# A change to a kernel

A Trainium2 kernel in raw Bass. Each change is traced through the code before it is run; then its result is given, and at the end why.

## The inputs

From the reference program:

~~~python
D_MODEL = 1024
BATCH = 1
SEQ = 256
DEPTH = 2
DEC_BATCH = 8
DEC_SEQ = 8
PAST_LEN = 1024
PAGE_SIZE = 128
N_A = DEPTH // 2
N_B = DEPTH - N_A
HEAD_DIM = 64
H_A = D_MODEL // HEAD_DIM
H_B = D_MODEL // HEAD_DIM
D_FF = ((8 * D_MODEL // 3 + 255) // 256) * 256
LORA_W = 64
LORA_A = 64
LORA_V = 32
LORA_G = 128
ATTN_BLOCK = 128
RMS_EPS = 1e-6
LNX_EPS = 64e-5
kernel_name = 'rwkv7_fox_yoco_macaron_step'
~~~

The reference program's inputs, by name, type and shape:

~~~text
x_prompt: float32 [1, 256, 1024]
x_sample: float32 [8, 8, 1024]
cache_k: float32 [80, 128, 16, 64]
cache_v: float32 [80, 128, 16, 64]
cache_logf: float32 [80, 128, 16]
state_wkv: float32 [1, 8, 16, 64, 64]
state_shift: float32 [1, 8, 1024]
page_table: int32 [8, 8]
ffn_norm: float32 [2, 2, 1024]
ffn_w_in: float32 [2, 2, 1024, 5632]
ffn_w_out: float32 [2, 2, 2816, 1024]
mix_norm: float32 [2, 1024]
rw_mu: float32 [1, 6, 1024]
rw_w_rkv: float32 [1, 3, 1024, 1024]
rw_w0: float32 [1, 1024]
rw_w1: float32 [1, 1024, 64]
rw_w2: float32 [1, 64, 1024]
rw_a0: float32 [1, 1024]
rw_a1: float32 [1, 1024, 64]
rw_a2: float32 [1, 64, 1024]
rw_v0: float32 [0, 1024]
rw_v1: float32 [0, 1024, 32]
rw_v2: float32 [0, 32, 1024]
rw_g1: float32 [1, 1024, 128]
rw_g2: float32 [1, 128, 1024]
rw_k_k: float32 [1, 1024]
rw_k_a: float32 [1, 1024]
rw_r_k: float32 [1, 16, 64]
rw_lnx_w: float32 [1, 1024]
rw_lnx_b: float32 [1, 1024]
rw_w_o: float32 [1, 1024, 1024]
kv_norm: float32 [1024]
w_kv: float32 [1024, 2048]
k_norm: float32 [64]
w_f: float32 [1024, 16]
b_f: float32 [16]
fox_w_q: float32 [1, 1024, 1024]
fox_q_norm: float32 [1, 64]
fox_w_o: float32 [1, 1024, 1024]
~~~

## The kernel

This version passes the check below. Parts that the changes do not touch are left out, as marked.

~~~python
from contextlib import ExitStack
import numpy as np
import concourse.bass as bass
from concourse import mybir
P = 128
D = 1024
DT = D // P
TP, BS, TS = 256, 8, 64
T = TP + TS
QS = TS // BS
H, HD = 16, 64
HP = H // 2
FF = 2816
FT = FF // P
PAST, PAGE = 1024, 128
PAGES = PAST // PAGE
C = 64
CHUNKS = T // C
RMS_EPS, LNX_EPS = 1e-6, 64e-5
SLAB = 2048
SLOTS = 4
# ... lines 22 to 28 left out
AX = mybir.AxisListType
PARAMS = ["ffn_norm", "mix_norm", "rw_mu", "rw_w0", "rw_a0", "rw_k_k", "rw_k_a", "rw_r_k",
          "rw_lnx_w", "rw_lnx_b", "kv_norm"]
PARAM_ROWS = {"ffn_norm": 4, "mix_norm": 2, "rw_mu": 6}
def plan_tiles():
    first, owner = {}, []
    def add(name, n, who="d"):
        first[name] = len(owner)
        owner.extend(who * n if len(who) == 1 else who)
# ... lines 38 to 121 left out
    add("k_rep", DT)
    add("v_tok", 6, "a")
# ... lines 124 to 138 stand in the diff
    return first, owner
def plan_slabs():
    slabs, first_slab, low_rank, count = [], {}, {}, [0] * SLOTS
    def take(slot, pieces=1):
# ... lines 143 to 145 left out
        first_slab[name] = len(slabs)
        for slot in slots:
# ... lines 148 to 174 left out
    same = (head[:, None] == head[None, :])
# ... lines 176 to 204 left out
    part, hd = i % C // H, i % H
# ... lines 206 to 208 left out
    sums = np.zeros((P, 38))
# ... lines 210 to 214 left out
    at, out = {}, []
    n = 0
    for name, a in m.items():
        at[name] = (n, n + a.shape[1])
# ... lines 219 to 221 left out
def build(nc, A, O):
    first, owner = plan_tiles()
    def tl(name, m):
        return first[name] + m if name in first else first[f"{name}.{m // 2}"] + m % 2
    at, const_np = const_arrays()
    N_CONST = const_np.shape[1]
    freed = {"d": [0], "a": [0]}
# ... lines 229 to 231 left out
    row_of, rows = {}, 0
# ... lines 233 to 237 left out
    slabs, first_slab, low_rank = plan_slabs()
# ... lines 239 to 241 left out
    with ExitStack() as ctx:
        def sb(name, shape, dt=F32):
            return ctx.enter_context(nc.sbuf_tensor(name, shape, dt))
        sems = {}
        def S(name):
            if name not in sems:
                sems[name] = ctx.enter_context(nc.semaphore(name))
            return sems[name]
        TW = DT * T
        h_f = sb("h", [P, TW])
        with nc.sbuf_tensor("xn", [P, TW], F32) as xn_f, nc.sbuf_tensor("ring", [P, 3, 2 * SLAB], F32) as ring, \
                nc.sbuf_tensor("arena", [P, 11 * TW], F32) as arena, nc.sbuf_tensor("extra", [P, 2048], F32) as extra:
# ... lines 254 to 261 left out
        s_pr = [sb("root", [P, 3 * P]), sb("rs", [P, 3 * P])]
        root, rs = (x[:, 0:T] for x in s_pr)
        pt_sb = sb("pt_sb", [1, BS * PAGES], I32)
        ps = ctx.enter_context(nc.psum_tensor("ps", [P, 8, 512], F32))
# ... lines 266 to 274 left out
        def K(name):
            return const[:, at[name][0]:at[name][1]]
        def prm(name, m, row=0):
            r = row_of[name] + row * DT + m
            return par[:, r // P, r % P:r % P + 1]
        ident, ones, pair = K("ident"), K("ones"), K("pair")
# ... lines 281 to 285 left out
        eps, eps_ln, b_f = sm(1), sm(1), sm(1)
# ... lines 287 to 295 left out
        hn_scale = sm(2)
        rms_col = sm(3)
        group = sm(4)
        o_kT = 2 * FT * T
        o_v, o_xh = o_kT + TW, o_kT + TW + 3 * D
# ... lines 301 to 306 left out
        xn_hi, xn_lo = feat(arena_r[:, o_xh:o_xh + TW]), feat(xn_r[:, :])
# ... lines 308 to 313 left out
        tile_done = S("tile_done")
        dve_freed = S("dve_freed_bank")
        act_freed = S("act_freed_bank")
        def bank(t, n=512, rows_=P):
            return ps[0:rows_, t % 8, 0:n]
        w_in = A["ffn_w_in"].rearrange("l s k m -> (l s) k m")
        w_out = A["ffn_w_out"].rearrange("l s k m -> (l s) k m")
        def cols(w, k0, k1, c0, n):
            return w[k0 * P:k1 * P, c0:c0 + n].rearrange("(k p) m -> p k m", p=P)
        def slot_(slot, r=False):
# ... lines 324 to 326 left out
        def slab(slot, k, n=256):
            return slot_(slot)[:, 0:k * n].rearrange("p (k m) -> p k m", k=k)
        def part(s, hi):
            slot, k, _ = slabs[s]
            return slot_(slot, True)[:, hi * SLAB:hi * SLAB + k * 256].rearrange("p (k m) -> p k m", k=k)
        def raw(s):
            return slab(slabs[s][0], slabs[s][1])
# ... lines 334 to 353 left out
        Z_ = sb("Z", [P, 512])[:, :].rearrange("p (m c) -> p m c", m=HP)
# ... lines 355 to 372 left out
        halves_of = [slice(0, HD), slice(HD, P)]
# ... lines 374 to 387 left out
        kT, k_raw = feat(arena[:, o_kT:o_kT + TW]), A_(2)
# ... lines 389 to 391 left out
        q_f = feat(arena[:, o_q:o_q + TW])
        q_sq = feat(arena[:, o_q + TW:o_q + 2 * TW])
# ... lines 394 to 398 left out
        def v_page(j):
            return arena[:, j * D:(j + 1) * D]
# ... lines 401 to 413 stand in the diff
        mask_new = arena[:, o7 + 7360:o7 + 7872].rearrange("p (b k) -> p b k", b=BS)
        o_sum = arena[:, o7 + 7872:o7 + 7936]
        o_own = arena[:, o7 + 8000:o7 + 8256].rearrange("p (g d) -> p g d", g=4)
        s_new, sst = extra[:, 0:64], extra[:, 320:336]
# ... lines 418 to 423 stand in the diff
        head_pick = extra_r[:, 608:608 + H]
        FIRST_CONST = at["ones"][1]
# ... lines 426 to 431 left out
        SCORES = [[(out_bank + 2 * j + n) % 8 for n in range(2)] for j in range(2)]
# ... lines 433 to 440 left out
        def _(sp):
            free_at = [None] * SLOTS
            def load(slot, pieces, frees):
                if free_at[slot]:
                    sp.wait_ge(*free_at[slot])
                for dst, src in pieces:
                    sp.dma_start(dst, src).then_inc(S(f"slab{slot}"), 16)
                free_at[slot] = frees
            def free_after(s, sem, value):
                free_at[slabs[s][0]] = (sem, value)
            def load_slab(s, src):
                load(slabs[s][0], [(raw(s), src)], None)
# ... lines 453 to 464 left out
            def load_ffn(n, between=None, G=None):
# ... lines 466 to 474 stand in the diff
                    for j in range(4):
                        sp.wait_ge(tile_done, i * 8 + (base - 8 + 2 * j + 2))
                        src = w[:, bass.ds(i * 512 + (j // 2 * 256 + j % 2 * FF), 256)]
                        slot = slabs[s0 + j][0]
                        sp.dma_start(slab(slot, DT), src.rearrange("(k p) m -> p k m", p=P)
                                     ).then_inc(S(f"slab{slot}"), 16)
# ... lines 481 to 497 left out
                            group_page(G + 16 + 3 * mp + s3)
# ... lines 499 to 505 stand in the diff
                sp.dma_start(const[:, FIRST_CONST:], A["const"][:, FIRST_CONST:]).then_inc(S("consts_in"), 16)
                sp.dma_start(arena[0:BS, 6 * TW:6 * TW + D], A["state_shift"][0]).then_inc(S("shift_in"), 16)
                sp.dma_start(w_f, A["w_f"].rearrange("(k p) n -> p k n", p=P)).then_inc(S("wf_in"), 16)
                sp.dma_start(b_f[0:H, :], A["b_f"].rearrange("(h a) -> h a", a=1)).then_inc(S("wf_in"), 16)
                sp.dma_start(pt_sb[:, :], A["page_table"].rearrange("(a b) n -> a (b n)", a=1)).then_inc(S("pt_in"), 16)
# ... lines 511 to 548 left out
            def load_k(b, j):
                G = b * PAGES + j
                if G >= K_BUFFERS:
                    sp.wait_ge(S("page_turned"), G - K_BUFFERS + 1)
                sp.dma_start(k_page(b, j), k_grouped[G].rearrange("g (u f) x -> (g u) (f x)", f=4)
                             ).then_inc(k_page_in(b, j)[0], 16)
            def load_v(b, j):
                if b:
                    sp.wait_ge(S("v_page_free"), (b - 1) * PAGES + j + 1)
# ... lines 558 to 575 stand in the diff
                load_slab(s, cols(dense["fo"], 0, DT, 256 * q, 256))
                free_after(s, tile_done, first["fo"] + 2 * q + 2)
# ... lines 578 to 592 stand in the diff
                t, g, j = first["y"] + i, i % 3, i // 3
                sp.wait_ge(*((act_freed, freed["a"][t + 1]) if i % 2 else (dve_freed, freed["d"][t + 1])))
# ... lines 595 to 597 left out
            sp.wait_ge(S("y_stored"), 96)
        @block.tensor
        def _(pe):
            def begin(t):
                if t >= 8:
                    who = owner[t - 8]
                    pe.wait_ge({"d": dve_freed, "a": act_freed}[who], freed[who][t - 7])
            def end(mm):
                mm.then_inc(tile_done, 1)
            def split(s):
                pe.wait_ge(S("w_lo"), s + 1)
            def mm3(out, s, k, mt, x_hi, x_lo, first_, last):
                cs = slice(mt * P, (mt + 1) * P)
# ... lines 611 to 613 left out
            def dve_done(t):
                pe.wait_ge(dve_freed, freed["d"][t + 1])
# ... lines 616 to 622 left out
            def gemm(name, x_hi, x_lo, ready=None, norm_name=None, parts=range(4)):
                for q in parts:
# ... lines 625 to 629 left out
                    for k, mt in order:
                        if k == 0:
                            begin(t + mt)
                        if ready and q == mt == 0:
                            if norm_name and k == DT - 1:
                                norm(norm_name)
                            pe.wait_ge(ready[0], ready[1] + k + 1)
                        mm = mm3(bank(t + mt, T), s, k, mt, x_hi[:, k, :], x_lo[:, k, :], k == 0, k == DT - 1)
                        if k == DT - 1:
# ... lines 639 to 649 stand in the diff
                        if stop and k == DT - 1 and j == mt == 0:
                            norm("ffn0")
                        mm = pe.matmul(ps[:, (base + mt) % 8, 0:T], part(j, s_hi)[:, k, mt * P:(mt + 1) * P], x[:, k, :],
                                       start=start and k == 0, stop=stop and k == DT - 1)
                        if stop and k == DT - 1:
# ... lines 655 to 664 stand in the diff
                one_pass(1, 1, low)
                pe.wait_ge(S("w_lo"), 2)
                one_pass(1, 0, high, stop=True)
            def ffn(n):
                name = f"ffn{n}"
                base, s0 = first[f"up{n}"], first_slab[f"up{n}"]
# ... lines 671 to 709 left out
                for mp in range(4):
                    for s3 in range(3):
# ... lines 712 to 714 left out
                        for mt in range(2):
# ... lines 716 to 723 left out
                            if s3 == 2:
                                end(mm)
# ... lines 726 to 737 stand in the diff
                t = first["x"] + m
                end(pe.transpose(ps[:, t % 8, TP:T], xt[0:TS, 2, m * P:(m + 1) * P], ident[0:TS, 0:TS]))
# ... lines 740 to 742 left out
            pe.wait_ge(S("squares"), norms.index("mix0") + 1)
# ... lines 744 to 798 left out
            def head_totals(name, src, ready, parts=1, ms=range(DT)):
                t, n = first[name], T // parts
                if 0 in ms:
                    begin(t)
                for m in ms:
                    pe.wait_ge(ready, m + 1)
                    g = m % 4 * 32
                    for j in range(parts):
                        c0 = 6 - m // 4 * 2 - 4 * j
                        mm = pe.matmul(ps[g:g + 32, t % 8, 0:n], K("sums")[:, c0:c0 + 32], src[:, m, j * n:j * n + n],
                                       start=(m < 4 and j == 0), stop=(m >= 4 and j == parts - 1))
                if DT - 1 in ms:
                    end(mm)
# ... lines 812 to 862 left out
            def mmul(out, lhsT, rhs, start=True, stop=True):
                return pe.matmul(out, lhsT, rhs, start=start, stop=stop)
# ... lines 865 to 1131 left out
            for e, src in enumerate((LF, FT_)):
                for g, n in ((0, P), (1, P), (2, TS)):
                    mm = pe.transpose(ps[0:n, t % 8, (3 * e + g) * H:(3 * e + g + 1) * H],
# ... lines 1135 to 1146 stand in the diff
            t = first["nf_rep"]
            begin(t)
            end(mmul(bank(t, TP), K("fsel")[0:H, :], FT_[:, 0:TP]))
            gemm("q", xn_hi, xn_lo, xn_ready("mix1"), "mix1")
            def head_groups(name, src):
                t = first[name]
                begin(t)
                out = bank(t).rearrange("p (c x t) -> p c x t", c=2, x=4)
                for x in range(4):
                    for g in range(4):
                        r = slice(32 * g, 32 * g + 32)
                        mm = mmul(out[r, :, x, :], ident[:, 32 * x:32 * x + 32], src[:, 2 * g:2 * g + 2, TP:T])
                end(mm)
            def turn_probabilities(b):
                for half in range(2):
                    pe.wait_ge(S("p_row"), b * 3 + half + 1)
                    if b:
                        pe.wait_ge(S("pT_ready"), 3 * b - 2 + half)
                    for m in range(4):
                        c = (4 * half + m) * P
                        mm = pe.transpose(ps[:, P_TURNED[half], m * P:(m + 1) * P], p_row[:, c:c + P], ident)
# ... lines 1168 to 1177 stand in the diff
                if e:
                    pe.wait_ge(S("fox_scored"), hd)
                elif m:
# ... lines 1181 to 1186 stand in the diff
                pe.matmul(ps[:, FOX, 0:P], q_f[pr, m, 0:P], kT[pr, m, 0:P], start=False, stop=False,
                          skip_group_check=True)
                pe.matmul(ps[:, FOX, P:3 * P], q_f[pr, m, P:2 * P], kT[pr, m, 0:2 * P], start=False, stop=True,
                          skip_group_check=True).then_inc(S("fox_scores"), 1)
# ... lines 1191 to 1209 left out
            def unit_scores(b, u):
# ... lines 1211 to 1218 left out
                bk, c0 = SCORES[b % 2][u // 2], u % 2 * 256
# ... lines 1220 to 1231 left out
                mm.then_inc(S("unit_scored"), 1)
            def own_scores(b):
# ... lines 1234 to 1239 stand in the diff
                        mm = mmul(ps[32 * c:32 * c + 32, OWN, 0:TS], q_cur[b % 2][:, x * 32:x * 32 + 32],
                                  kT[:, x, TP:T], e == 0, e == 1)
                mm.then_inc(S("s_done"), 1)
            def page_outputs(b, j):
# ... lines 1244 to 1254 left out
                mm.then_inc(S("v_page_free") if j < PAGES else S("outputs_done"), 1)
            def turn_output(b):
                pe.wait_ge(S("o_sum"), b + 1)
                pe.wait_ge(S("p_row"), b * 3 + 1)
# ... lines 1259 to 1277 stand in the diff
                    fox_turn(2 * b)
                unit_scores(b, 3)
# ... lines 1280 to 1323 left out
        def _(act):
            def filled(t):
                act.wait_ge(tile_done, t + 1)
            def hi(s):
                slot, k, value = slabs[s]
                act.wait_ge(S(f"slab{slot}"), value)
                act.activation(part(s, 1), raw(s), ACT.Copy).then_inc(S("w_hi"), 1)
# ... lines 1331 to 1345 left out
            def root_mean(name):
                t = first["norm_" + name]
                filled(t)
                act.activation(root[:, :], bank(t, T), ACT.Sqrt, bias=eps, scale=1.0 / D).then_inc(act_freed, 1)
# ... lines 1350 to 1355 left out
            def ffn(n):
                base, s0 = first[f"up{n}"], first_slab[f"up{n}"]
                d0 = freed["d"][base]
                def ups(i):
                    for j in range(4):
                        slot, _, value = slabs[s0 + j + 2]
# ... lines 1362 to 1389 left out
                for mp in range(4):
# ... lines 1391 to 1394 left out
                    if n < 3:
                        for m in (2 * mp, 2 * mp + 1):
                            next_input(("mix0", "kv", "mix1")[n], f"down{n}", m)
                        if n == 0 and mp == 2:
# ... lines 1399 to 1409 stand in the diff
            ffn(0)
            t = first["norm_mix0"]
            filled(t)
            act.activation(rms_col, bank(t, 3), ACT.Sqrt, bias=eps, scale=1.0 / D).then_inc(act_freed, 1)
# ... lines 1414 to 1608 left out
            def head_roots(name, src_name, src, dst, sq_sem, norm_name, ahead=4, out=None, before_root=None):
# ... lines 1610 to 1621 left out
                act.activation(to, bank(first[name], to.shape[1]), ACT.Sqrt, bias=eps,
                               scale=1.0 / HD).then_inc(act_freed, 1)
# ... lines 1624 to 1630 left out
            for g, n in ((0, P), (1, P), (2, TS)):
                for j in range(2):
                    t = first["v_tok"] + 2 * g + j
                    filled(t)
                    act.activation(v_tok[0:n, g, j * 512:(j + 1) * 512], bank(t, 512, n), ACT.Copy).then_inc(act_freed, 1)
            act.wait_ge(S("k_stored"), 48)
            ffn(2)
            def own_columns(name, dst):
# ... lines 1639 to 1645 stand in the diff
                               bias=sst[:, 4:5], accum_out=sst[:, 11 + g:12 + g]).then_inc(S("p_row"), 1)
            def own_exp(b):
                act.activation(p_row[:, PAST:PAST + TS], s_new, ACT.Exp,
                               bias=sst[:, 4:5], accum_out=sst[:, 13:14]).then_inc(S("p_row"), 1)
# ... lines 1650 to 1680 left out
            def past_forget(b, half):
                if b:
                    act.wait_ge(S("unit_scored"), 4 * b if half else 4 * b - 2)
                elif not half:
                    act.wait_ge(dve_freed, freed["d"][first["q"] + DT])
                    act.wait_ge(S("nF_ready"), 1)
                nf = nfk[:, b, 4 * half:4 * half + 4, :].rearrange("p j h -> p (j h)")
                act.activation(nfk_rep[:, 512 * half:512 * half + 512].rearrange("p (n q) -> p n q", q=QS),
# ... lines 1689 to 1695 stand in the diff
                    page_exp(b - 1, 0)
# ... lines 1697 to 1731 left out
        def _(dve):
            steps = [0]
            def link(ins):
                steps[0] += 1
                ins.then_inc(S("dve_step"), 1)
                dve.wait_ge(S("dve_step"), steps[0])
            def filled(t):
                dve.wait_ge(tile_done, t + 1)
            def free(ins, n=1):
                ins.then_inc(dve_freed, n)
            TT, TS_, STT, CP = dve.tensor_tensor, dve.tensor_scalar, dve.scalar_tensor_tensor, dve.tensor_copy
            def low(out, x, high):
                return TT(out, x, high.bitcast(F32), ALU.subtract)
            def lo(s):
                dve.wait_ge(S("w_hi"), s + 1)
                low(part(s, 0), raw(s), part(s, 1)).then_inc(S("w_lo"), 1)
            def inverse_root(name):
                t = first["norm_" + name]
                dve.wait_ge(act_freed, freed["a"][t + 1])
                link(dve.reciprocal(rs[:, :], root[:, :]))
            def low_input(name, m):
                dve.wait_ge(S("xn_hi"), split_norms.index(name) * DT + m + 1)
                STT(x_lo[name][:, m, :], h[:, m, :], prm(gain[name][0], m, gain[name][1]),
                    x_hi[name][:, m, :].bitcast(F32), ALU.mult, ALU.subtract).then_inc(S("xn_split"), 1)
# ... lines 1756 to 1766 left out
                    dve.sem_inc(S("squares"), 1)
# ... lines 1768 to 1783 left out
            def ffn(n):
# ... lines 1785 to 1845 left out
                if following in gain:
                    low_input(following, DT - 2)
                    low_input(following, DT - 1)
# ... lines 1849 to 1866 stand in the diff
            ffn(0)
# ... lines 1868 to 1895 left out
            def head_rn(name, root_, rn):
                dve.wait_ge(act_freed, freed["a"][first[name] + 1])
                dve.reciprocal(rn, root_).then_inc(S("rn_ready"), 1)
            def copy_out(name, dst, ahead=4, between=(), norm_name=None):
# ... lines 1900 to 2220 left out
            CP(F_tok[:, 0:2, :], both[:, 1, 0:2, :])
            CP(lf_tok[0:TS, 2, :], both[0:TS, 0, 2, :])
# ... lines 2223 to 2239 stand in the diff
                t = first["nf_rep"]
                filled(t)
                link(TS_(hi_, bank(t, TP), -1.0, None, ALU.mult))
# ... lines 2243 to 2256 stand in the diff
                        K("qpick").unsqueeze(1).to_broadcast([P, BS, QS]), ALU.mult))
                link(dve.tensor_reduce(fq_all, fq, AX.X, ALU.add))
                link(CP(mid, r1))
                link(TT(r1, r1, mid.bitcast(F32), ALU.subtract))
                fp = K("fpart")
                link(TS_(hi_, hi_.bitcast(F32), fp[:, 0:1], None, ALU.mult))
                link(STT(hi_, mid.bitcast(F32), fp[:, 1:2], hi_.bitcast(F32), ALU.mult, ALU.add))
                link(STT(hi_, r1, fp[:, 2:3], hi_.bitcast(F32), ALU.mult, ALU.add))
# ... lines 2265 to 2288 stand in the diff
                TT(s[:, :], ps[:, FOX, 0:3 * P], K("causal"), ALU.add).then_inc(S("fox_scored"), 1)
                dve.wait_ge(S("fox_scored"), hd + 1)
                dve.tensor_reduce(st[:, 0:1], s[:, 0:P], AX.X, ALU.max)
                link(dve.tensor_reduce(st[:, 1:2], s[:, P:3 * P], AX.X, ALU.max))
                link(TT(st[:, 2:4], st[:, 0:2], F_tok[:, 0:2, hd], ALU.add))
                TT(st[:, 4:6], F_tok[:, 0:2, hd], st[:, 2:4], ALU.subtract).then_inc(S("s_ready"), 1)
            def fox_sums(hd):
                st = fstat[:, hd % 2, :]
                dve.wait_ge(S("e_ready"), 2 * hd + 2)
                dve.reciprocal(st[:, 8:10], st[:, 6:8]).then_inc(S("fox_sums"), 1)
# ... lines 2299 to 2316 left out
            def scaled_output(b):
# ... lines 2318 to 2320 left out
                dve.tensor_reduce(o_sum, o_own.rearrange("p g d -> p d g"), AX.X, ALU.add).then_inc(S("o_sum"), 1)
            def new_masks():
                link(dve.memset(mask_new.rearrange("p b k -> p (b k)"), NEG))
                for b in range(BS):
                    ins = CP(mask_new[:, b, b * QS:(b + 1) * QS], K("new"))
                link(ins)
# ... lines 2327 to 2341 stand in the diff
                    probability_sums(b - 1)
                    scaled_output(b - 1)
# ... lines 2344 to 2366 left out
        def _(pool):
# ... lines 2368 to 2427 left out
            pool.dma_start(O["logf_sample"].rearrange("b t h -> (b t) h"), lf_tok[0:TS, 2, :]).then_inc(S("logf_stored"), 16)
            pool.wait_ge(tile_done, first["logf_tok"] + 1)
            pool.wait_ge(S("pt_in"), 16)
            with pool.Fori(0, BS) as b:
                for j in range(PAGES):
                    page = pool.value_load(pt_sb[0:1, bass.ds(b * PAGES + j, 1)], min_val=0,
                                           max_val=A["cache_k"].shape[0] - 1)
# ... lines 2435 to 2440 stand in the diff
                pool.tensor_tensor(q_cur[b % 2].rearrange("p (x g q) -> p x g q", x=DT, g=4),
                                   q_f[:, :, b * QS + TP:(b + 1) * QS + TP].unsqueeze(2).to_broadcast([P, DT, 4, QS]),
                                   group.unsqueeze(1).unsqueeze(3).to_broadcast([P, DT, 4, QS]), ALU.mult
                                   ).then_inc(S("q_cur"), 1)
# ... lines 2445 to 2450 left out
            def out_low(m):
                pool.wait_ge(S("o_hi"), m + 1)
                pool.tensor_tensor(oT_lo[:, m, 0:TP], oT[:, m, 0:TP], oT_hi[:, m, 0:TP].bitcast(F32), ALU.subtract
# ... lines 2454 to 2460 stand in the diff
                probabilities(2 * b)
# ... lines 2462 to 2470 left out
def param_rows(inputs):
    rows = [np.reshape(inputs[name], (-1, P)) for name in PARAMS]
    rows += [np.tile(np.reshape(inputs[name], (1, HD)), 2) for name in ("k_norm", "fox_q_norm")]
# ... lines 2474 to 2482 left out
def kernel(**inputs):
# ... lines 2484 to 2486 left out
    arrays, A, O = {}, {}, {}
# ... lines 2488 to 2491 left out
    for name, a in given.items():
        arrays["in_" + name] = a
        A[name] = nc.dram_tensor("in_" + name, a.shape, mybir.dt.from_np(a.dtype), kind="ExternalInput").ap()
    for name, shape in _OUTS:
        O[name] = nc.dram_tensor("out_" + name, shape, F32, kind="ExternalOutput").ap()
# ... lines 2497 to 2499 left out
~~~

## The check

Each version is built for the chip and then run in the instruction-level simulator with its race detector on. The run must end, and the outputs must be finite and agree with the reference within bounds. A version can fail by a data race, a semaphore race, a deadlock, NaN or inf, wrong values, a read of memory that it has not written, or a refusal by the build. The simulator fills memory that was never written with NaN and refuses most reads of bytes that still belong to an earlier tile.

## Change 1, to the kernel above

~~~diff
--- before.py
+++ after.py
@@ -124,15 +124,17 @@
     add("k_tok", 6)
     add("logf_tok", 1)
     ffn(2)
-    add("fk_past", 4)
+    add("fk_past", 2)
     add("fq_col", 1)
     add("nf_rep", 1)
     add("norm_mix1", 1, "a")
     add("q", DT)
+    add("q_norm_s", 1, "a")
+    add("q_rep_s", 1)
+    add("q_norm", 1, "a")
+    add("q_own", 1, "a")
     add("k_own", 1, "a")
-    add("q_norm", 1, "a")
-    add("q_rep", DT)
-    add("q_own", 1, "a")
+    add("q_rep", DT // 2)
     add("fo", DT)
     ffn(3)
     add("y", 6, "dadada")
@@ -401,13 +403,13 @@
         K_BUFFERS = 12
         def k_page(b, j):
             n = (b * PAGES + j) % K_BUFFERS
-            return ring[:, n // 4, n % 4 * D:n % 4 * D + D]
+            return ring[:, n // 4, n % 4 * D:n % 4 * D + D] if n < 8 else arena[:, o_xh + (n - 8) * D:o_xh + (n - 7) * D]
         def k_page_in(b, j):
             G = b * PAGES + j
             return S(f"k_page{G % K_BUFFERS}"), 16 * (G // K_BUFFERS + 1)
         y_tok = arena[:, 3 * TW:3 * TW + 3 * D].rearrange("p (g d) -> p g d", g=3)
         o7 = o_xh
-        k_feat = [arena[:, o7 + j * 2048:o7 + (j + 1) * 2048] for j in range(2)]
+        k_feat = [ring[:, 2, j * 2048:(j + 1) * 2048] for j in range(2)]
         p_row = arena[:, o7 + 4096:o7 + 5184]
         p_T = arena[:, o7 + 5184:o7 + 6336].rearrange("p (g c) -> p g c", g=9)
         nfk_rep = arena[:, o7 + 6336:o7 + 7360]
@@ -418,6 +420,7 @@
         q_cur = [extra[:, 64:320], extra[:, 336:592]]
         nfk = extra[:, 640:1664].rearrange("p (b j h) -> p b j h", b=BS, j=PAGES)
         lfp = nfk
+        upto = Z_.rearrange("p m c -> p (m c)")[:, 0:P]
         FT_, LF = extra[0:H, 0:T], extra[0:H, T:2 * T]
         lw = [extra[0:H, (2 + j) * T:(3 + j) * T] for j in range(4)]
         nF = extra_r[:, 1664:2048]
@@ -466,9 +469,13 @@
                 base, s0 = first[f"up{n}"], first_slab[f"up{n}"]
                 w = w_in[n]
                 for j in range(4):
-                    if j == 2 and between:
-                        between()
-                    load_slab(s0 + j, cols(w, 0, DT, j // 2 * 256 + j % 2 * FF, 256))
+                    if n == j == 0:
+                        sp.dma_start(raw(0)[:, 0:4], cols(w, 0, 4, 0, 256)).then_inc(S("first_half"), 16)
+                        load(slabs[0][0], [(raw(0)[:, 4:8], cols(w, 4, 8, 0, 256))], None)
+                    else:
+                        load_slab(s0 + j, cols(w, 0, DT, j // 2 * 256 + j % 2 * FF, 256))
+                if between:
+                    between()
                 if n == 0:
                     sp.wait_ge(S("pt_in"), 16)
                 with sp.Fori(1, 5) as i:
@@ -499,7 +506,7 @@
             xt = arena[:, 3 * TW:3 * TW + 3 * D].rearrange("p (g d) -> p g d", g=3)
             sp.dma_start(const[:, 0:FIRST_CONST], A["const"][:, 0:FIRST_CONST]).then_inc(S("const_in"), 16)
             for g in range(2):
-                sp.dma_start(xt[:, g, :], A["x_prompt"][0, g * P:(g + 1) * P, :]).then_inc(S("x_in"), 16)
+                sp.dma_start(xt[:, g, :], A["x_prompt"][0, g * P:(g + 1) * P, :]).then_inc(S(f"x_in{g}"), 16)
             sp.dma_start(xt[0:TS, 2, :], A["x_sample"].rearrange("b t d -> (b t) d")).then_inc(S("xs_in"), 16)
             sp.dma_start(par_f[:, 0:rows], A["params"]).then_inc(S("param_in"), 16)
             def other_consts():
@@ -558,18 +565,22 @@
                 sp.dma_start(v_page(j), A["cache_v"][bass.ds(page_of(b, j), 1)].rearrange("a t h d -> (a t) (h d)")
                              ).then_inc(S(f"v_page{j}"), 16)
             sp.wait_ge(tile_done, first["down2"] + DT)
-            for j in range(PAGES - 1):
+            for j in range(PAGES):
                 load_v(0, j)
             sp.wait_ge(S("k_grouped"), 16 * BS * PAGES)
-            for q in range(3):
+            for q in range(2):
                 sp.wait_ge(tile_done, first["q"] + 2 * q + 2)
                 for j in range(4 * q, 4 * q + 4):
                     load_k(j // PAGES, j % PAGES)
-            sp.wait_ge(S("page_space"), 1)
-            load_v(0, PAGES - 1)
-            for slot in range(3):
+            for j in range(4, 8):
+                load_k(1, j)
+            sp.wait_ge(tile_done, first["q"] + DT)
+            for j in range(4):
+                load_k(1, j)
+            for slot in range(2):
                 last = max(G for G in range(BS * PAGES) if G % K_BUFFERS // 4 == slot)
                 free_at[slot] = (S("page_turned"), last + 1)
+            free_at[2] = (S("unit_scored"), 4 * BS)
             free_at[3] = (S("outputs_done"), BS)
             def load_output_slab(q):
                 s = first_slab["fo"] + q
@@ -578,15 +589,15 @@
             for b in range(BS):
                 for j in range(PAGES):
                     ahead, behind = b * PAGES + j + K_BUFFERS, b * PAGES + j - 4
-                    if b == BS - 1 and j % 4 == 0:
-                        load_output_slab(j // 4)
-                    if ahead < BS * PAGES:
+                    if b == BS - 1 and j == 0:
+                        load_output_slab(0)
+                    if 2 * PAGES <= ahead < BS * PAGES:
                         load_k(ahead // PAGES, ahead % PAGES)
                     if behind >= PAGES:
                         load_v(behind // PAGES, behind % PAGES)
             for j in range(4, PAGES):
                 load_v(BS - 1, j)
-            for q in (3, 2):
+            for q in (3, 1, 2):
                 load_output_slab(q)
             load_ffn(3)
             for i in range(6):
@@ -639,11 +650,13 @@
                             end(mm)
             def xn_ready(name):
                 return S("xn_split"), split_norms.index(name) * DT
-            def one_pass(j, s_hi, x, ready=None, start=False, stop=False):
+            def one_pass(j, s_hi, x, ready=None, start=False, stop=False, second=None):
                 base = first["up0"] + 2 * j
                 for k in range(DT):
                     if ready:
                         pe.wait_ge(S(ready), k + 1)
+                    if k == 4 and second:
+                        pe.wait_ge(S(second), 1)
                     for mt in range(2):
                         if start and k == 0:
                             begin(base + mt)
@@ -655,10 +668,10 @@
                             end(mm)
             def first_slabs():
                 high, low = x_hi["ffn0"], x_lo["ffn0"]
-                pe.wait_ge(S("w_hi"), 1)
-                one_pass(0, 1, high, "xn_hi", start=True)
-                pe.wait_ge(S("w_lo"), 1)
-                one_pass(0, 0, high)
+                pe.wait_ge(S("first_hi"), 1)
+                one_pass(0, 1, high, "xn_hi", start=True, second="w_hi")
+                pe.wait_ge(S("first_lo"), 1)
+                one_pass(0, 0, high, second="w_lo")
                 pe.wait_ge(S("w_hi"), 2)
                 one_pass(1, 1, high, start=True)
                 one_pass(0, 1, low, "xn_split", stop=True)
@@ -726,12 +739,16 @@
                         if s3 < 2:
                             mm.then_inc(S("down_slab_used"), 1)
             xt = arena[:, 3 * TW:3 * TW + 3 * D].rearrange("p (g d) -> p g d", g=3)
+            pe.wait_ge(S("warm_ready"), 1)
+            for _ in range(10):
+                pe.matmul(ps[:, 0, 0:P], rs[:, 0:P], rs[:, 0:P], start=True, stop=True)
             pe.wait_ge(S("const_in"), 16)
-            pe.wait_ge(S("x_in"), 32)
-            for m in range(DT):
-                t = first["x"] + m
-                begin(t)
-                for g in range(2):
+            for g in range(2):
+                pe.wait_ge(S(f"x_in{g}"), 16)
+                for m in range(DT):
+                    t = first["x"] + m
+                    if g == 0:
+                        begin(t)
                     pe.transpose(ps[:, t % 8, g * P:(g + 1) * P], xt[:, g, m * P:(m + 1) * P], ident)
             pe.wait_ge(S("xs_in"), 16)
             for m in range(DT):
@@ -1135,12 +1152,15 @@
                                       src[:, g * P:g * P + n], ident[0:H, 0:H])
             end(mm)
             ffn(2)
-            pe.wait_ge(S("lfp_in"), 16 * BS * PAGES)
-            for j in range(4):
+            pe.wait_ge(S("upto_ready"), 1)
+            pe.wait_ge(S("lfp_summed"), PAGES - 1)
+            for j in range(2):
                 t = first["fk_past"] + j
                 begin(t)
-                end(mmul(bank(t), K("later") if j < 2 else ones,
-                         lfp.rearrange("p b j h -> p (b j h)")[:, j % 2 * 512:j % 2 * 512 + 512]))
+                bs = slice(4 * j, 4 * j + 4)
+                mmul(bank(t), K("later"), lfp[:, bs].rearrange("p b j h -> p (b j h)"), True, False)
+                end(mmul(bank(t).rearrange("p (b j h) -> p b j h", b=4, j=PAGES)[:, :, 0:PAGES - 1], upto,
+                         lfp[:, bs, 1:PAGES], False, True))
             t = first["fq_col"]
             begin(t)
             end(mmul(bank(t, TS), K("selcol")[0:H, :], FT_[:, TP:T]))
@@ -1168,10 +1188,33 @@
                     mm.then_inc(S("p_turned"), 1)
                 pe.wait_ge(S("p_row"), b * 3 + 3)
                 pe.transpose(ps[0:TS, SCORES[b % 2][1], 0:P], p_row[:, PAST:PAST + TS], ident).then_inc(S("p_turned"), 1)
-            head_groups("k_own", kT)
-            head_totals("q_norm", q_sq, S("q_sq"), 2)
-            head_rep("q_rep", rs, parts=2)
-            dve_done(first["q_rep"] + DT - 1)
+            def query_totals(name, c0, n, parts, squares):
+                t = first[name]
+                begin(t)
+                for m in range(DT):
+                    pe.wait_ge(S("q_sq"), squares if m == DT - 1 else m + 1)
+                    g = m % 4 * 32
+                    for j in range(parts):
+                        row = 6 - m // 4 * 2 - 4 * j
+                        mm = pe.matmul(ps[g:g + 32, t % 8, 0:n], K("sums")[:, row:row + 32],
+                                       q_sq[:, m, c0 + j * n:c0 + j * n + n],
+                                       start=(m < 4 and j == 0), stop=(m >= 4 and j == parts - 1))
+                end(mm)
+            def query_rep(t, ms, n, parts, rn):
+                begin(t)
+                for i, m in enumerate(ms):
+                    r = slice(m % 4 * 32, m % 4 * 32 + 32)
+                    for j in range(parts):
+                        for e, pr in enumerate(halves_of):
+                            row, at_ = 4 * j + m // 4 * 2 + e, (i * parts + j) * n
+                            mm = pe.matmul(ps[pr, t % 8, at_:at_ + n], K("rows")[r, row:row + 1].to_broadcast([32, HD]),
+                                           rn[r, :], start=True, stop=True)
+                end(mm)
+            query_totals("q_norm_s", TP, TS, 1, DT)
+            pe.wait_ge(S("q_rn"), 1)
+            query_rep(first["q_rep_s"], range(DT), TS, 1, rs[:, 0:TS])
+            query_totals("q_norm", 0, P, 2, DT + 1)
+            dve_done(first["q_rep_s"])
             head_groups("q_own", q_f)
             def fox_scores(hd):
                 m, e = hd // 2, hd % 2
@@ -1181,6 +1224,7 @@
                     pe.wait_ge(S("o_hi"), m)
                 if hd == 0:
                     pe.wait_ge(S("nF_ready"), 1)
+                    dve_done(first["q_rep"])
                 pr = halves_of[e]
                 pe.matmul(ps[:, FOX, 0:3 * P], head_pick[pr, hd:hd + 1].to_broadcast([HD, P]), nF[pr, :],
                           start=True, stop=False, skip_group_check=True)
@@ -1234,6 +1278,8 @@
                 act_done(first["k_own"])
                 if b:
                     pe.wait_ge(S("pT_ready"), 3 * b - 1)
+                else:
+                    dve_done(first["q_rep"] + 3)
                 for e in range(2):
                     for c in range(4):
                         x = 2 * c + e
@@ -1259,19 +1305,26 @@
                 for pr in halves_of:
                     mm = mmul(ps[pr, SCORES[b % 2][0], 0:P], o_sum, ident)
                 mm.then_inc(S("o_turned"), 1)
+            unit_scores(0, 0)
+            head_groups("k_own", kT)
+            pe.wait_ge(S("q_rn"), 2)
+            for i in range(4):
+                query_rep(first["q_rep"] + i, (2 * i, 2 * i + 1), P, 2, rs[:, TS:TS + P])
+            unit_scores(0, 1)
+            unit_scores(0, 2)
+            fox_scores(0)
+            fox_scores(1)
             for b in range(BS):
                 last = b == BS - 1
-                fox_scores(2 * b)
-                unit_scores(b, 0)
                 if b:
+                    fox_scores(2 * b)
+                    unit_scores(b, 0)
                     turn_probabilities(b - 1)
-                unit_scores(b, 1)
-                fox_scores(2 * b + 1)
-                if b:
+                    unit_scores(b, 1)
+                    fox_scores(2 * b + 1)
                     for j in range(4):
                         page_outputs(b - 1, j)
-                unit_scores(b, 2)
-                if b:
+                    unit_scores(b, 2)
                     for j in range(4, PAGES + 1):
                         page_outputs(b - 1, j)
                 if not last:
@@ -1399,11 +1452,19 @@
                             act.activation(fstat[:, 0, 0:1], eps, ACT.Sqrt)
             act.wait_ge(S("eps_ready"), 2)
             act.activation(fstat[:, 0, 0:1], eps, ACT.Sqrt)
-            hi(0)
-            act.wait_ge(S("param_in"), 16)
-            for m in range(DT):
+            def first_high(m):
                 act.wait_ge(dve_freed, freed["d"][first["x"] + m + 1])
                 high("ffn0", m)
+            act.wait_ge(S("param_in"), 16)
+            first_high(0)
+            first_high(1)
+            act.wait_ge(S("first_half"), 16)
+            act.activation(part(0, 1)[:, 0:4], raw(0)[:, 0:4], ACT.Copy).then_inc(S("first_hi"), 1)
+            first_high(2)
+            act.wait_ge(S(f"slab{slabs[0][0]}"), 16)
+            act.activation(part(0, 1)[:, 4:8], raw(0)[:, 4:8], ACT.Copy).then_inc(S("w_hi"), 1)
+            for m in range(3, DT):
+                first_high(m)
             hi(1)
             for m in range(DT):
                 square("ffn0", m)
@@ -1639,7 +1700,24 @@
                 filled(first[name])
                 act.activation(dst[:, :, TP:T], bank(first[name]).rearrange("p (x t) -> p x t", x=DT), ACT.Copy
                                ).then_inc(act_freed, 1)
-            head_roots("q_norm", "q", q_f, q_sq, "q_sq", "mix1", 2, root[:, 0:T // 2], lambda: own_columns("k_own", kT))
+            def query_square(m, cs):
+                act.activation(q_sq[:, m, cs], q_f[:, m, cs], ACT.Square).then_inc(S("q_sq"), 1)
+            def query_root(name, c0, n):
+                filled(first[name])
+                act.activation(root[:, c0:c0 + n], bank(first[name], n), ACT.Sqrt, bias=eps, scale=1.0 / HD
+                               ).then_inc(act_freed, 1)
+            for m in range(DT - 1):
+                if m in (0, 2):
+                    hi(first_slab["q"] + m // 2 + 2)
+                if m == 0:
+                    root_mean("mix1")
+                act.wait_ge(dve_freed, freed["d"][first["q"] + m + 1])
+                query_square(m, slice(0, T))
+            act.wait_ge(S("q_last"), 1)
+            query_square(DT - 1, slice(TP, T))
+            query_root("q_norm_s", 0, TS)
+            act.wait_ge(dve_freed, freed["d"][first["q"] + DT])
+            query_square(DT - 1, slice(0, TP))
             def page_exp(b, g):
                 act.wait_ge(S("less_max"), b + 1)
                 act.activation(p_row[:, g * 512:(g + 1) * 512], ps[:, SCORES[b % 2][g], :], ACT.Exp,
@@ -1689,7 +1767,10 @@
                                nf.unsqueeze(2).to_broadcast([P, 4 * H, QS]), ACT.Copy
                                ).then_inc(S("nfk_rep"), 1)
             past_forget(0, 0)
+            query_root("q_norm", TS, P)
+            act.wait_ge(S("q_cur"), 1)
             own_columns("q_own", q_f)
+            own_columns("k_own", kT)
             for b in range(BS):
                 last = b == BS - 1
                 if b:
@@ -1849,18 +1930,22 @@
                 if following:
                     add_square(following, DT - 2)
                     add_square(following, DT - 1)
+            dve.memset(rs[:, 0:P], 1.0).then_inc(S("warm_ready"), 1)
             dve.memset(eps, RMS_EPS).then_inc(S("eps_ready"), 1)
             dve.memset(eps_ln, LNX_EPS).then_inc(S("eps_ready"), 1)
             for m in range(DT):
                 filled(first["x"] + m)
                 free(CP(h[:, m, :], bank(first["x"] + m, T)))
+            for half, (ready, done) in enumerate((("first_hi", "first_lo"), ("w_hi", "w_lo"))):
+                k = slice(4 * half, 4 * half + 4)
+                dve.wait_ge(S(ready), 1)
+                low(part(0, 0)[:, k], raw(0)[:, k], part(0, 1)[:, k]).then_inc(S(done), 1)
+            dve.wait_ge(dve_freed, freed["d"][first["x"] + DT])
+            for m in range(DT):
+                low_input("ffn0", m)
             dve.wait_ge(S("param_in"), 16)
             link(TS_(omka, par[:, row_of["rw_k_a"] // P, row_of["rw_k_a"] % P:row_of["rw_k_a"] % P + DT],
                      -1.0, 1.0, ALU.mult, ALU.add))
-            dve.wait_ge(dve_freed, freed["d"][first["x"] + DT])
-            lo(0)
-            for m in range(DT):
-                low_input("ffn0", m)
             for m in range(DT):
                 add_square("ffn0", m)
             lo(1)
@@ -2223,17 +2308,14 @@
             free(CP(F_tok[0:TS, 2, :], both[0:TS, 1, 2, :]))
             dve.wait_ge(dve_freed, freed["d"][t + 1])
             dve.sem_inc(S("logf_tok_ready"), 1)
+            TS_(upto, K("later"), -1.0, 1.0, ALU.mult, ALU.add).then_inc(S("upto_ready"), 1)
             ffn(2)
             def past_copies():
-                for j in range(4):
+                for j in range(2):
                     filled(first["fk_past"] + j)
                 for j in range(2):
                     free(CP(nfk.rearrange("p b j (c g) -> p (b j) g c", c=4)[:, 32 * j:32 * j + 32],
                             bank(first["fk_past"] + j).rearrange("p (n g c) -> p n g c", g=4, c=4)))
-                for hb in range(2):
-                    t = first["fk_past"] + 2 + hb
-                    free(CP(tot[hb].rearrange("p b j (c g) -> p (b j) g c", c=4),
-                            bank(t).rearrange("p (n g c) -> p n g c", g=4, c=4)))
                 t = first["fq_col"]
                 filled(t)
                 free(CP(F_row, bank(t, TS)))
@@ -2243,14 +2325,6 @@
                 free(STT(r1, bank(t, TP), -1.0, hi_.bitcast(F32), ALU.mult, ALU.subtract))
                 dve.wait_ge(dve_freed, freed["d"][t + 1])
             hi_, r1, mid = nF[:, P:3 * P], extra[:, 336:336 + TP], extra_r[:, 0:TP]
-            tot = [arena[:, 7 * D + hb * 512:7 * D + (hb + 1) * 512].rearrange("p (b j h) -> p b j h", b=4, j=PAGES)
-                   for hb in range(2)]
-            def later_pages(hb):
-                bs = slice(4 * hb, 4 * hb + 4)
-                for j in range(PAGES - 2, -1, -1):
-                    if j < PAGES - 2:
-                        link(TT(tot[hb][:, :, j + 1, :], tot[hb][:, :, j + 1, :], tot[hb][:, :, j + 2, :], ALU.add))
-                    link(TT(nfk[:, bs, j, :], nfk[:, bs, j, :], tot[hb][:, :, j + 1, :], ALU.add))
             def query_forgets():
                 fq = tmp_fq.rearrange("p (b q) -> p b q", b=BS)
                 link(TT(fq, F_row.rearrange("p (b q) -> p b q", b=BS),
@@ -2265,24 +2339,45 @@
                 CP(head_pick, K("fpick"))
                 link(CP(nF[:, 0:P], nF[:, P:2 * P].bitcast(F32)))
                 dve.sem_inc(S("nF_ready"), 1)
-            dve.tensor_reduce(group, ident.rearrange("p (g u) -> p g u", g=4), AX.X, ALU.add).then_inc(S("group_ready"), 1)
+            link(dve.tensor_reduce(group, ident.rearrange("p (g u) -> p g u", g=4), AX.X, ALU.add))
+            dve.sem_inc(S("group_ready"), 1)
             past_copies()
-            copy_out("q", q_f, 2, between=(lambda: later_pages(0), lambda: later_pages(1), query_forgets), norm_name="mix1")
-            dve.sem_inc(S("page_space"), 1)
             def turn_page(b, j):
                 unit = (b * PAGES + j) // 2
                 if unit >= 2:
                     dve.wait_ge(S("unit_scored"), unit - 1)
                 dve.wait_ge(*k_page_in(b, j))
                 dve.transpose(k_feat[unit % 2][:, j % 2 * D:(j % 2 + 1) * D], k_page(b, j)).then_inc(S("page_turned"), 1)
-            turn_page(0, 0)
-            head_rn("q_norm", root[:, 0:T // 2], rs[:, 0:T // 2])
-            turn_page(0, 1)
-            for m in range(DT):
-                t = first["q_rep"] + m
+            def query_reciprocal(name, c0, n):
+                dve.wait_ge(act_freed, freed["a"][first[name] + 1])
+                dve.reciprocal(rs[:, c0:c0 + n], root[:, c0:c0 + n]).then_inc(S("q_rn"), 1)
+            def query_scaled(t, x):
                 filled(t)
-                free(STT(q_f[:, m, :], q_f[:, m, :], hn_scale[:, 1:2], bank(t, T), ALU.mult, ALU.mult))
-            dve.wait_ge(dve_freed, freed["d"][first["q_rep"] + DT])
+                free(STT(x, x, hn_scale[:, 1:2], bank(t).rearrange("p (x t) -> p x t", x=x.shape[1]), ALU.mult, ALU.mult))
+            for m in range(DT - 1):
+                t = first["q"] + m
+                if m in (0, 2):
+                    lo(first_slab["q"] + m // 2 + 2)
+                if m == 0:
+                    inverse_root("mix1")
+                    query_forgets()
+                if m == 6:
+                    for j in range(4):
+                        turn_page(0, j)
+                filled(t)
+                free(TT(q_f[:, m, :], bank(t, T), rs[:, :], ALU.mult))
+            t = first["q"] + DT - 1
+            filled(t)
+            TT(q_f[:, DT - 1, TP:T], bank(t, T)[:, TP:T], rs[:, TP:T], ALU.mult).then_inc(S("q_last"), 1)
+            free(TT(q_f[:, DT - 1, 0:TP], bank(t, T)[:, 0:TP], rs[:, 0:TP], ALU.mult))
+            dve.wait_ge(dve_freed, freed["d"][first["q"] + DT])
+            query_reciprocal("q_norm_s", 0, TS)
+            query_scaled(first["q_rep_s"], q_f[:, :, TP:T])
+            filled(first["q_own"])
+            TT(q_cur[0].rearrange("p (x g q) -> p x g q", x=DT, g=4),
+               bank(first["q_own"]).rearrange("p (x t) -> p x t", x=DT)[:, :, 0:QS].unsqueeze(2).to_broadcast([P, DT, 4, QS]),
+               group.unsqueeze(1).unsqueeze(3).to_broadcast([P, DT, 4, QS]), ALU.mult).then_inc(S("q_cur"), 1)
+            query_reciprocal("q_norm", TS, P)
             def fox_scored(hd):
                 s, st = s_pr[hd % 2], fstat[:, hd % 2, :]
                 dve.wait_ge(S("fox_scores"), hd + 1)
@@ -2327,15 +2422,25 @@
                 link(TT(mask_new, mask_new, F_row.unsqueeze(1).to_broadcast([P, BS, TS]), ALU.subtract))
             for b in range(BS):
                 last = b == BS - 1
-                turn_page(b, 2)
-                turn_page(b, 3)
-                fox_scored(2 * b)
-                turn_page(b, 4)
-                turn_page(b, 5)
-                fox_scored(2 * b + 1)
-                fox_sums(2 * b)
-                turn_page(b, 6)
-                turn_page(b, 7)
+                if b == 0:
+                    for i in range(4):
+                        if i % 2 == 0:
+                            turn_page(0, 4 + i)
+                            turn_page(0, 5 + i)
+                        query_scaled(first["q_rep"] + i, q_f[:, 2 * i:2 * i + 2, 0:TP])
+                    fox_scored(0)
+                    fox_scored(1)
+                    fox_sums(0)
+                else:
+                    turn_page(b, 2)
+                    turn_page(b, 3)
+                    fox_scored(2 * b)
+                    turn_page(b, 4)
+                    turn_page(b, 5)
+                    fox_scored(2 * b + 1)
+                    fox_sums(2 * b)
+                    turn_page(b, 6)
+                    turn_page(b, 7)
                 fox_sums(2 * b + 1)
                 half_max(b)
                 if b:
@@ -2435,6 +2540,12 @@
                     pool.dma_start(lfp[:, bass.ds(b, 1), j, :].rearrange("p b h -> p (b h)"),
                                    A["cache_logf"][bass.ds(page, 1)].rearrange("a t h -> (a t) h")
                                    ).then_inc(S("lfp_in"), 16)
+            pool.wait_ge(S("lfp_in"), 16 * BS * PAGES)
+            for n, j in enumerate(range(PAGES - 2, -1, -1)):
+                if n:
+                    pool.wait_ge(S("lfp_summed"), n)
+                pool.tensor_tensor(lfp[:, :, j, :], lfp[:, :, j, :], lfp[:, :, j + 1, :], ALU.add
+                                   ).then_inc(S("lfp_summed"), 1)
             def queries(b):
                 if b >= 2:
                     pool.wait_ge(S("s_done"), b - 1)
@@ -2454,7 +2565,6 @@
                                    ).then_inc(S("o_low"), 1)
             pool.wait_ge(S("group_ready"), 1)
             pool.wait_ge(act_freed, freed["a"][first["q_own"] + 1])
-            queries(0)
             for b in range(BS):
                 if b + 1 < BS:
                     queries(b + 1)
~~~

### Trace

1. Hunks in order.
- `plan_tiles`: `fk_past` 4→2; after `q` come `q_norm_s`(a), `q_rep_s`(d), `q_norm`(a), `q_own`(a), `k_own`(a), `q_rep`×4(d), then `fo`.
- Buffers: K pages 8..11 move to the arena at `o_xh`; `k_feat` moves to `ring[:, 2]`; `upto` lies in `Z_`.
- `load_ffn`: slab 0 comes in two halves (`first_half`); `between` moves after slab 3. `x_in` splits in two.
- SP: all `load_v(0, j)` go early, K prefetch changes, `free_at[2]` changes, fo order becomes 0,3,1,2.
- PE: split first pass, warm matmuls, transposes by g, `fk_past` by suffix sums, new query norms, reordered b=0 scores.
- ACT: `first_high`, query squares and roots, `k_own` after `q_own`.
- DVE: warm memset, split low part, `upto`, `tot` removed, query loop, `q_cur[0]`.
- Pool: suffix sums on `lfp`; `queries(0)` removed.

2. Start. The warm matmuls read `rs[:, 0:P]`, written by `dve.memset(...).then_inc(S("warm_ready"), 1)`. They write bank 0, and the later transpose into it is on PE too. `begin(t)` for the eight x tiles does not wait, since t<8. Each g writes its own 128 columns, and the third group carries `end`. `x_in0` and `x_in1` are separate, each at 16, so partial DMA counts cannot mix.

3. Slab 0. The first DMA gives `first_half` 16, the second gives `slab0` 16; ACT waits on each before its half. DVE low 0 waits `first_hi`, low 1 waits `w_hi`. PE waits `first_hi` and, at k=4, `w_hi`; then `first_lo` and `w_lo`. Can this cycle? ACT reaches `w_hi` after `first_high(2)`, which needs only x copies that DVE has already issued. `low_input("ffn0", m)` reads `par` before DVE's own param wait, but it waits `xn_hi`, which ACT raises after `param_in`. That is ordered.

4. `fk_past` arithmetic. Pool forms S_j = l_j + S_{j+1} for j=6..0, each trip waiting n increments of `lfp_summed`; the last leaves 7. PE waits 7 = `PAGES - 1`. later·S_j + (1−later)·S_{j+1} = later·l_j + ones·S_{j+1}, which equals the old sum. Page 7 gets only later·S_7, correct. The first matmul starts the entire bank, so has_written is set in all 512 columns and the second matmul adds on 0:7 pages. On the chip this is right.

5. Does the check accept it? The second `mmul` stops only a subset of the started columns, without `skip_group_check`, whereas `fox_scores` passes that flag. The Trainium skill says `last_mm` behaves like 0 and gives no rule for this check. It stays an open risk.

6. `upto`. TS_ computes 1−later into `Z_`, and PE waits `upto_ready`. Earlier PE readers of Z finish before `logf_tok`, which DVE has passed. Whether some DMA still reads Z is left out. In `past_copies` both fk tiles are filled before nfk, which aliases lfp, is overwritten.

7. Ring and arena. SP puts pages 0..3 in ring 0 after q tiles 0,1, and pages 4..7 in ring 1 after q tiles 2,3, so slab q sits in slot q. DVE turns pages 0..3 at m=6, after `filled(q+5)`: slab 2's tiles are complete, so ring 2 may be overwritten. `load_k(1, 4)` is G=12, n=0, waiting `page_turned` 1; G=15 waits 4. DVE supplies all four at m=6, needing only pages already loaded. G=8..11 land on `xn_hi` and beyond it, after `tile_done` q+8. They cover o_xh..+4096 and p_row starts at +4096, so they touch without overlap. The main loop resumes at ahead=16 (b=0, j=4), waiting 5. The last is 63. No page is skipped: 0..7, 12..15, 8..11, 16..63.

8. V page 7 loads early; its old conflict was `tot` at 7*D, now gone. `free_at[2]` waits `unit_scored` 32 = 4·8, the last reader of `k_feat`.

9. Bank map, relative to q: q 0..7, q_norm_s 0, q_rep_s 1, q_norm 2, q_own 3, k_own 4, q_rep 5,6,7,0, fo from 1. PE issues the tiles in just that order. ACT frees norm_mix1, q_norm_s, q_norm, q_own, k_own in plan order. DVE frees q, q_rep_s, q_rep. `out_bank` is left out; if it is fo's bank, SCORES[0] is (1,2) and SCORES[1] is (3,4). Bank 1 is free by `dve_done(q_rep_s)` and bank 2 by `q_rn` ≥ 2 before unit (0,2). FOX and OWN get waits on q_rep and q_rep+3, which fits banks 5 and 0.

10. Query norms. `q_sq`: seven full squares, the eighth for TP:T, the ninth for 0:TP. PE waits 8 for q_norm_s and 9 for q_norm. Root 0:64 and 64:192 are disjoint, and so are the rs ranges. q_rep_s writes 8·64=512 columns; each q_rep tile writes 2·2·128=512. Row index goes up to 4+2+1=7; sums columns up to 6+32=38. DVE scales q_f samples after the q_norm_s totals, so ACT's squares have read them. PE reads for q_own follow `dve_done(q_rep_s)`.

11. `q_cur[0]`: DVE reads one PSUM input and one SBUF input, legal. ACT's `own_columns("q_own")` waits `q_cur` 1, so the bank is never shared. Can Pool's increment for b=1 meet the wait first? Pool waits `act_freed` for q_own, which follows DVE's increment. Ordered. `group` is linked before use. `mid` at extra 0:256 and r1 at 336:592 are used up in linked steps before q_cur overwrites them.

12. b=0 cycle test. PE unit (0,0) needs pages 0,1 and q_cur. DVE turns 4,5 needing `unit_scored` 1; then scales q_rep 0,1; turns 6,7 needing 2. PE's four `query_rep` need only q+5..q+7 and q_norm_s freed plus `q_rn` 2, so unit (0,1) follows without those scalings. Unit (0,2) needs pages 4,5. fox_scores(0) waits q_rep tile 0 freed, covering m=0,1. fox_scores(1) waits `fox_scored` 1, which DVE reaches after turn 7. No cycle. fox_scored(1) overwrites rs only after every q_rep tile is filled.

13. fo order: slab 1 is now loaded after slab 3 (possibly page_turned 64). The ACT and DVE places that take it are left out; the printed lines close no cycle.

14. Weighing: no fault is certain. The riskiest new access is `k_feat` in ring 2 at m=6, closed by `filled(first["q"] + 5)` in the preceding trip. The remaining doubts are the group check on fk_past, the use of Z, and the hidden bank names. The forecast is a pass.

Verdict before the run: it passes the check (chance of passing: 66 in 100).

### Result

The version failed with a data race.

~~~text
PsumBankConflict: PSUM bank conflict (core 0): PE WRITE(ps) and the earlier PE WRITE(ps) both use PSUM bank 0, partitions 0-31, and nothing orders them: the earlier instruction is PE instruction #8371 and engine PE is only synchronized with PE instructions through #8370. PSUM collision: two Tensor Engine matmuls from different row tiles (stationary operands at SBUF partitions 0 and 32, tiling mode 32x64) write the same PSUM bank quadrant (partitions 0-63 and 0-63) without ordering. The PE array runs different row tiles of one tiling mode concurrently; on trn2 this is NRT error 1004 (PSUM_COLLISION) at 4 or more fp32 columns per matmul and silently wrong sums at 1-2 columns.
Prior Instruction I-10070 :  PE Matmult wait:S[dve_freed_bank]>=390 out=[dt.float32@ps_set:[[4096, 64], [1, 64]]] in=[dt.float32@rs_set:[[384, 32], [1, 64]], dt.float32@const_set+2765:[[3029, 32], [0, 64]]] start_tensor_calc=True stop_tensor_calc=True tile_size=(32, 64) tile_position=(0, 0) 
Current Instruction I-10072 :  PE Matmult out=[dt.float32@ps_set+64:[[4096, 64], [1, 64]]] in=[dt.float32@rs_set+12288:[[384, 32], [1, 64]], dt.float32@const_set+99693:[[3029, 32], [0, 64]]] start_tensor_calc=True stop_tensor_calc=True tile_size=(32, 64) tile_position=(32, 0) 
~~~

## Trying a fix

Both writes named are PE matmuls into bank 0. The earlier, I-10070, has operands at partition 0 and columns 0:64; the current, I-10072, has operands at partition 32 and columns 64:128. That is `query_rep` for `q_rep_s`: `r` starts at `m % 4 * 32`, so m=0 and m=1 use row tiles 0 and 32, both writing partitions 0-63. The change packed several `m` into one bank, so PE queue order no longer suffices. Each `q_rep` tile, with two `m`, has the same slip. All writes into one bank need one row tile. `ident` column `m % 4 * 32 + row` picks the same row over all 128 partitions, likely matching `rows`, whose definition is left out. This keeps the packed banks and needs no semaphore wait between groups.

~~~diff
--- before.py
+++ after.py
@@ -1204,10 +1204,9 @@
                 begin(t)
                 for i, m in enumerate(ms):
-                    r = slice(m % 4 * 32, m % 4 * 32 + 32)
                     for j in range(parts):
                         for e, pr in enumerate(halves_of):
-                            row, at_ = 4 * j + m // 4 * 2 + e, (i * parts + j) * n
-                            mm = pe.matmul(ps[pr, t % 8, at_:at_ + n], K("rows")[r, row:row + 1].to_broadcast([32, HD]),
-                                           rn[r, :], start=True, stop=True)
+                            row, at_ = m % 4 * 32 + 4 * j + m // 4 * 2 + e, (i * parts + j) * n
+                            mm = pe.matmul(ps[pr, t % 8, at_:at_ + n], ident[:, row:row + 1].to_broadcast([P, HD]),
+                                           rn, start=True, stop=True)
                 end(mm)
             query_totals("q_norm_s", TP, TS, 1, DT)
~~~

Every `query_rep` matmul now spans all 128 rows, leaving one row tile and two column halves on separate partitions. The highest `ident` column is 96+7=103. The unused rows of `rs` should be finite, since the totals write all four groups and `eps` keeps the roots positive, so zero weights add nothing. The remaining risks are the meaning of `rows` and a later fault in the reordered b=0 work, which the first stop could have hidden. Chance of passing: 77 in 100.

The patched version passed the check.

The run bears out that the row-tile collision is gone, and that an `ident` column agrees with `K("rows")` within the check's bounds; that equality was a guess at a left-out definition. "All writes into one bank need one row tile" is too strong: a wait between them would also serve. The patch cures the fault and keeps the packed banks and the rest of the change. It was not run on a chip.

## Why change 1 failed

The deciding rule is on the Trainium skill's PSUM page: different row tiles may run at once but must not write one bank × quadrant at the same time, so software has to order such writes. Disjoint columns do not help. Before the change, `add("q_rep", DT)` gave each `m` its own bank, which likely kept the row tiles apart.

The fault is real on trn2. At 64 columns the page gives error 1004; this kernel was not run on one.

The trace in hindsight. Step 10 went wrong. It counted columns and row indices, but assumed that matmuls on one engine with disjoint columns need nothing more. Step 9 treated bank sharing only as a matter of tile order and freeing. Neither looked at the start partition of `rn[r, :]`, although `m % 4 * 32` stood beside a fixed `t % 8` in a loop over `range(DT)`. Step 14 therefore left the row tiles out of its remaining doubts and wrongly forecast a pass.

Step 13's "possibly page_turned 64" holds if fo slab 3 sits in slot 0; the slot plan is left out. The last G with `G % K_BUFFERS // 4 == 1` is 55, giving 56; 64 belongs to slot 0.

Step 5's doubt about the `fk_past` group is settled for this check: the patched version keeps those lines and passed.

To carry over. When small-K matmuls that used one PSUM bank each are packed into a shared bank, list the start partition of each one's SBUF operands: different row tiles of one tiling mode writing the same bank and quadrant need an ordering, separate banks or a common row tile, even with disjoint columns on one engine.
